# A change to a kernel

A Trainium2 kernel in raw Bass. Each change is traced through the code before it is run; then its result is given, and at the end why.

## The inputs

From the reference program:

~~~python
D_MODEL = 1024
BATCH = 1
SEQ = 256
DEPTH = 2
MIX_WIDTH = D_MODEL
GDN_HEADS = 4
GDN_HEAD_DIM = 128
GDN_WIDTH = GDN_HEADS * GDN_HEAD_DIM
GDN_CONV = 4
GDN_CHUNK = 64
NSA_HEADS = 8
NSA_KV_HEADS = 2
NSA_HEAD_DIM = 64
NSA_WIDTH = NSA_HEADS * NSA_HEAD_DIM
NSA_KV_WIDTH = NSA_KV_HEADS * NSA_HEAD_DIM
CMP_LEN = 32
CMP_STRIDE = 16
CMP_HIDDEN = 2 * NSA_HEAD_DIM
SEL_BLOCK = 64
N_SELECT = 16
WINDOW = 512
Q_BLOCK = 128
ROPE_THETA = 500000.0
ROT_DIM = NSA_HEAD_DIM // 4
D_FF = 2816
N_ADA = 9
NORM_EPS = 1e-6
IN_SIZES = (3 * GDN_WIDTH, GDN_WIDTH, GDN_HEADS, GDN_HEADS,
            NSA_WIDTH, NSA_KV_WIDTH, NSA_KV_WIDTH, NSA_KV_WIDTH,
            NSA_KV_WIDTH, NSA_KV_WIDTH, NSA_KV_WIDTH, 3 * NSA_HEADS)
IN_WIDTH = sum(IN_SIZES)
N_MIXERS = 2
N_META = 16
BLOCK = 128
EPS = 1e-6
NEG_INF = -1e30
FOX_HEADS = 16
FOX_HEAD_DIM = D_MODEL // FOX_HEADS
FOX_IN = 3 * D_MODEL + FOX_HEADS
FOX_FORGET_BIAS = 2.0
HG_HEADS = 8
HG_KEY_DIM = 128
N_GROUPS = 4
TOP_K = 2
def setup_inputs(seed=0):
    out = dict(first_inputs(seed))
    for name, value in second_inputs(seed + 1).items():
        if name != "x":
            out[name + "_2"] = value
    return out
def setup_inputs(seed=0):
    import zlib
    import numpy as np
    out = dict(_drawn_inputs(seed))
    spreads = {}
    factors = {'norm_g': 2.789,
     'gdn_norm_g': 5.031,
     'cmp_pe_k': 4.696,
     'nsa_norm_g': 4.081,
     'fox_norm_2': 3.613,
     'fox_b_f_2': 2.75,
     'fox_q_norm_2': 4.021,
     'fox_k_norm_2': 7.068,
     'hg_norm_2': 3.996,
     'hg_b_f_2': 64.0,
     'hg_lb_logits_2': 2.976,
     'hg_o_norm_2': 14.468,
     'moe_b_grp_2': 23.765,
     'moe_b_rt_2': 16.221,
     'moe_norm_2': 6.003}
    for name, (base, spread) in spreads.items():
        noise = np.random.default_rng([zlib.crc32(name.encode()), seed]).standard_normal(out[name].shape)
        drawn = base * np.exp(spread * noise) if base else spread * noise
        out[name] = jnp.asarray(drawn.astype(out[name].dtype))
    for name, factor in factors.items():
        out[name] = (out[name] * factor).astype(out[name].dtype)
    return out
~~~

## The kernel

This version passes the check below. Parts that the changes do not touch are left out, as marked.

~~~python
import itertools
from contextlib import ExitStack
import numpy as np
import concourse.bass as bass
from concourse import mybir
P = 128
D = 1024
KC = D // P
T1 = 256
META = 16
T2 = T1 + META
DEPTH = 2
# ... lines 13 to 17 left out
W = 64
SLOTS = 2 * T2
# ... lines 20 to 25 left out
RING = 8
# ... lines 27 to 29 left out
KT2 = ((0, META), (META, P), (META + P, P))
# ... lines 31 to 33 left out
HI_RING = 6
# ... lines 35 to 45 left out
CONST, NCONST = layout([("ident", P), ("ones", P), ("invf", 1), ("eps", 1), ("upper", P), ("negrow", T2), ("strict", P),
# ... lines 47 to 55 left out
def stage_list():
    out = [("ada", 0, 0, ADA_FIRST)]
    for l in range(DEPTH):
        out += [("ffn", l, 0), ("mix", l), ("ffn", l, 1)]
    return out + [("final",), ("fox",), ("moe", 0), ("hg",), ("moe", 1)]
# ... lines 61 to 76 left out
    first = MIX_FIRST[l] + sum(MIX_ADA[l][:p])
    return range(first, first + MIX_ADA[l][p]) if p < 6 else ()
def share_slab(l, i, step):
    return 2 + 3 * step + share_past(l, i, step) + (3 if step + 1 < FFN_STEPS else 1)
# ... lines 81 to 86 stand in the diff
        if st[0] == "ada":
            out += [("ada", st[1], s) for s in range(st[2], st[3])]
        elif st[0] == "ffn":
            out += [("gate", st[1], st[2], 0, "pe"), ("up", st[1], st[2], 0, "pe")]
            for s in range(FFN_STEPS):
# ... lines 92 to 95 left out
                out += [("ada", layer, i) for i in range(lo, hi)]
        elif st[0] == "mix":
            for p, i in enumerate(MIX_ORDER):
                out += [("cmpw", st[1], s, "pe") for s in range(2)] if p == 8 else []
                out += [("mixin", st[1], i, "pe")] + [("ada", st[1], n) for n in mix_share(st[1], p)]
# ... lines 101 to 106 left out
        elif st[0] == "moe":
# ... lines 108 to 117 left out
HG_CUT = META + P
# ... lines 119 to 126 left out
def fox_work(n):
    return [(w[0], int(w[1:])) for w in FOX_FILL.get(n, ())]
# ... lines 129 to 138 left out
def releases(plan):
    count = dict(up_done=0, y_done=0, ada_sum=0, proj_done=0, xu=0, xd=0)
    out = []
    for s in plan:
# ... lines 143 to 152 left out
        elif s[0] == "edown":
            name, n = "xd", 1
# ... lines 155 to 161 left out
        elif s[0] == "ada":
# ... lines 163 to 168 left out
def slab_jobs(s):
    return {"mixin": (2, 2, 3, 3, 2, 2, 6, 6, 2, 2, 2, 3, 3, 2), "cmpw": (1, 4), "mixout": (18, 2, 2, 2), "foxout": (10, 2, 2, 2), "hgout": (10, 2, 2, 2),
            "foxin": (2,) * 8 + (3,) * 4,
            "hgin": (2,) * 8 + (3,) * 4 + (2,) * 4}.get(s[0], (2,) * 4)[s[-2]]
def stage_jobs(st):
# ... lines 174 to 195 left out
    elif st[0] == "hg":
        out += [("hq", c, c // 2, c % 2 * P, "act") for c in range(2 * KC)]
        value = lambda t: [("hv", (i, t), 8 + i, 0, "act") for i in range(4)]
        gate = lambda c0: [("hgate", c, 12 + c // 2, c % 2 * P, "act") for c in range(c0, c0 + 4)]
        out += value(0) + value(1) + gate(0) + value(2) + gate(4)
# ... lines 201 to 204 left out
def job_table(stages):
    jobs, read, n = [], [], {"act": 0, "dve": 0}
    for st in stages:
        for j in stage_jobs(st):
            n[j[4]] += 1
            jobs.append(j)
# ... lines 211 to 217 stand in the diff
        h += KC if st[0] != "ada" else 0
        if st[0] == "ffn":
            steps += FFN_STEPS
            out.append(("y_added", KC * (steps // FFN_STEPS)))
        elif st[0] == "moe":
            out.append(("moe_x", MOE_ADDS * (st[1] + 1)))
        elif st[0] in ("mix", "fox", "hg"):
# ... lines 225 to 235 left out
def slab_array(s, a):
    k = s[0]
    part = lambda w, i, at=0: rows(w[:, at + i * COLS:at + (i + 1) * COLS], KC)
    if k == "ada":
# ... lines 240 to 270 left out
def vec_pack(a):
    two = lambda v: np.concatenate([v, v]).reshape(P, 1)
    conv = a["gdn_conv_w"].reshape(DEPTH * 4 * 12, P)
    parts = {
        "c": cols(a["c"][0], KC), "ada_b": cols(a["ada_b"], DEPTH * NADA), "norm_g": cols(a["norm_g"], DEPTH * 3 * KC),
        "final_g": cols(a["final_norm_g"], KC), "conv": conv.T, "gdn_g": a["gdn_norm_g"].T,
        "nsa_g": np.concatenate([two(a["nsa_norm_g"][l]) for l in range(DEPTH)], axis=1),
        "fox_g": cols(a["fox_norm_2"], KC), "qg": two(a["fox_q_norm_2"][0]), "kg": two(a["fox_k_norm_2"][0]),
# ... lines 279 to 290 left out
def const_pack():
    r = np.arange(P)
    q, k = r[:, None], r[None, :]
    out = {"ident": np.eye(P), "ones": np.ones((P, P)), "upper": q <= k, "strict": k < q, "blk64": q // 64 == k // 64}
# ... lines 295 to 332 left out
class Marks:
# ... lines 334 to 340 left out
    def value(self, engine, key):
        return self.noted[engine][key] if self.noted else 1
def build(nc, ap, stages, marks):
    plan = slab_plan(stages)
    free, arrive = releases(plan), arrivals(plan)
    with ExitStack() as ctx:
        sb = lambda name, shape, dt=F32: ctx.enter_context(nc.sbuf_tensor(name, shape, dt))
# ... lines 348 to 355 left out
        sq = sb("sq", [P, KC, T2])
        hid = sb("hid", [P, 2, 2, T2])
# ... lines 358 to 363 left out
        ps = ctx.enter_context(nc.psum_tensor("ps", [P, 8, 512], F32))
        col = lambda name, i=0, n=1: vec[:, VEC[name][0] + i:VEC[name][0] + i + n]
        cst = lambda name, i=0, n=P: const[:, CONST[name][0] + i:CONST[name][0] + i + n]
        ident, ones, upper = cst("ident"), cst("ones"), cst("upper")
# ... lines 368 to 377 left out
        aside = [v.rearrange("p (k n) -> p k n", k=2) for v in
                 (sq.rearrange("p k n -> p (k n)")[:, 0:SLAB], view(21264, SLAB))]
        s = {n: sem(n) for n in (
            "consts", "tables_in", "x_in", "meta_in", "pos_in", "cond_ready", "cond_rows", "cond_wide", "table_ready", "act_chain", "dve_chain",
            "sq_ready", "ss_ready", "rstd_ready", "h_mul", "h_ready", "ada_sum", "w_hi", "w_lo",
            "h_hi", "h_lo",
            "up_done", "silu_done", "hid_done", "y_done", "y_added", "aside_in", "proj_done", "proj_act",
            "proj_dve", "rope_ready", "out_done", "pe_step", "act_step", "dve_step",
            "xu", "xd", "moe_x",
            *(f"{n}{l}" for l in range(2) for n in ("gb_in", "gb_ps", "gb_ready", "gated", "d_up", "d_silu", "d_hid",
                                                    "d_y", "dense_pe", "dense_act", "dense_dve",
                                                    "sparse_pe", "sparse_act", "sparse_dve")))}
        slot_loaded = [sem(f"slot{i}_loaded") for i in range(RING)]
        def slab_here(eng, i):
            slot, value = arrive[i]
            eng.wait_ge(slot_loaded[slot], value)
# ... lines 394 to 401 left out
        def _(sp):
            sp.dma_start(vec[:, 0:VEC_EARLY], ap["vec"][:, 0:VEC_EARLY]).then_inc(s["consts"], 16)
            sp.dma_start(const[:, 0:CONST_EARLY], ap["const"][:, 0:CONST_EARLY]).then_inc(s["consts"], 16)
            sp.dma_start(x[:, :, META:T2], ap["xT"].rearrange("p (k n) -> p k n", k=KC)).then_inc(s["x_in"], 16)
            def load_tables():
                sp.dma_start(x[:, :, 0:META], ap["metaT"].rearrange("p (k n) -> p k n", k=KC)).then_inc(s["meta_in"], 16)
                sp.dma_start(arena[:, 0:T1].bitcast(I32), ap["pos"]).then_inc(s["pos_in"], 16)
                sp.dma_start(vec[:, VEC_EARLY:], ap["vec"][:, VEC_EARLY:]).then_inc(s["tables_in"], 16)
                sp.dma_start(const[:, CONST_EARLY:], ap["const"][:, CONST_EARLY:]).then_inc(s["tables_in"], 16)
            def load(i):
                if i >= RING:
                    name, value = free[i - RING]
                    sp.wait_ge(s[name], value)
                if paired(plan, i):
                    name, value = free[i + 1 - RING]
                    sp.wait_ge(s[name], value)
                    both = ap["slabs"][i:i + 2].rearrange("n p w -> (n p w)").rearrange("(p w) -> p w", p=P)
                    sp.dma_start(ring[:, i % RING:i % RING + 2, :].rearrange("p n w -> p (n w)"), both)\
# ... lines 420 to 422 left out
                sp.dma_start(ring[:, i % RING, 0:w], ap["slabs"][i, :, 0:w]).then_inc(slot_loaded[i % RING], 16)
            edges = list(itertools.accumulate(len(slab_plan([st])) for st in stages))
            moe_at = {at - 6 * NE + 2 + RING: q for q, (at, st) in enumerate(zip(edges, stages)) if st[0] == "moe"}
            for i in range(len(plan)):
                if i in moe_at:
                    q = moe_at[i]
                    sp.wait_ge(s["ss_ready"], sum(r[0] != "ada" for r in stages[:q + 1]))
                    for hh in range(2):
                        sp.dma_start(aside[hh].rearrange("p k n -> p (k n)"), ap["aside"][2 * stages[q][1] + hh])\
                            .then_inc(s["aside_in"], 16)
                if not (i and paired(plan, i - 1)):
                    load(i)
# ... lines 435 to 443 stand in the diff
            def mark(ins, *key):
                marks.put(name(engine), key)
                ins.then_inc(s[name(engine)], 1)
            def await_(other, *key):
                eng.wait_ge(s[name(other)], marks.value(name(other), key))
            return mark, await_
        jobs, job_read = job_table(stages)
# ... lines 451 to 456 stand in the diff
        blocks = [slice(32 * b, 32 * b + 32) for b in range(4)]
        KCMP, HC, VCMP, CB = SMALL + 264, 11108, 11168, 11296
        VB, KBE, KD, DECT, LL, QE, TT, OT, NW, STATE, VN = (11300, 12324, 13348, 14372, 15396, 16420, 17444, 18468,
                                                           19492, 20004, 20516)
# ... lines 461 to 473 left out
        nsa_out = hid.rearrange("p a b n -> p (a b n)")[:, 0:2 * 4 * P].rearrange("p (i n) -> p i n", i=2)
# ... lines 475 to 477 left out
        def taken(eng, q, *key):
            name, value = job_read[job_at[q] + mix_jobs.index(key)]
            eng.wait_ge(s[name], value)
        before = lambda q, e: sum(j[4] == e for j in jobs[:job_at[q]])
# ... lines 482 to 522 left out
        XE, PM, PRQ, ROWS, HTOK, XS, SILE, HTE, HIDE, YSB, GE, GTMP = (2620, 3644, 5276, 5470, 6560, 9632, 14496, 15008,
# ... lines 524 to 528 left out
        POSQ, SLOT, SLQ, GATE = GBC, RT + 392, RT + 398, RT + 404
# ... lines 530 to 532 left out
        def up_at(e, k, hh):
            return (4 * e if e < 2 else 8 + 6 * (e - 2)) + 2 * k + hh
        def down_at(e, hh):
            return (6 + 6 * e if e + 1 < NE else 6 * NE - 4) + hh
# ... lines 537 to 546 left out
        def split_seq(q, st):
            return [i for i in split_slabs if slab_at[q] <= i < slab_at[q + 1]] if st[0] == "ffn" else []
        def norm_of(st):
            if st[0] == "ffn" or st[0] == "mix":
# ... lines 551 to 553 left out
            name, at = {"final": ("final_g", 0), "fox": ("fox_g", 0), "hg": ("hg_g", 0)}.get(st[0], ("moe_g", None))
# ... lines 555 to 558 left out
        def sum_slab(eng, i):
            _, l, at = plan[i]
            slab_here(eng, i)
            wt = ring[:, i % RING, :].rearrange("p (f k) -> p f k", f=2)
# ... lines 563 to 569 left out
        def _(pe):
            trip = [None]
            def w(name, value, per_trip):
                pe.wait_ge(s[name], value if trip[0] is None else trip[0] * per_trip + value)
# ... lines 574 to 577 left out
            def run_jobs(q, st, lo, hi, slab, job, rhs=h, h_at=None, behind=False):
                n = T1 if st[0] == "mix" else T2
                seen = None
                for i, (kind, idx, sl, c0, _) in list(enumerate(stage_jobs(st)))[lo:hi]:
# ... lines 582 to 592 left out
                    wt = slab_view(nth_slab(st, slab, sl))
                    if kind == "cmp":
                        wt = slab_view(nth_slab(st, slab, sl), 16)
# ... lines 596 to 631 left out
                    elif kind in ("vtok", "gba", "fv", "hv"):
# ... lines 633 to 635 left out
                        if kind == "gba":
                            wt = ring[:, nth_slab(st, slab, sl) % RING, 0:KC * 32].rearrange("p (k n) -> p k n", k=KC)
# ... lines 638 to 652 left out
            def pe_l2(q, l, idx, b):
                if idx % 2 == 0:
                    await_("act", q, "sq", idx // 2)
# ... lines 656 to 920 left out
            def hg_scan(q, st, slab, job):
# ... lines 922 to 1000 left out
                for p in range(2):
                    await_("act", q, "hosq", 1 + p)
                    for c in range(4):
                        mm = nc.tensor.matmul(ps[:, p, c * P:(c + 1) * P], ones, sq[:, 4 * p + c, HG_CUT:T2], start=True,
# ... lines 1005 to 1015 left out
            def keep_clock(b, n):
                for _ in range(n):
                    nc.tensor.matmul(bank(b, T2), ident, h[:, 0, 0:T2], start=True, stop=True)
            def unread(b, n):
                for _ in range(n):
                    nc.tensor.matmul(bank(b, T1), ident, const[:, 0:T1], start=True, stop=True)
            def sort_tokens(q, l):
# ... lines 1023 to 1025 left out
                for u in range(3):
                    un = KT2[u][1]
                    mm = nc.tensor.matmul(ps[:, 7, 0:NE], ones[0:un], m3[0:un, u], start=(u == 0), stop=(u == 2))
                mark(mm, q, "count")
                for t in range(3):
                    for u in range(t + 1):
                        un = KT2[u][1]
                        mm = nc.tensor.matmul(ps[:, 6, NE * t:NE * t + NE], (upper if u == t else ones)[0:un], m3[0:un, u],
# ... lines 1034 to 1039 left out
            def gather(q, half, mark_at, wait_at, banks, ks=range(KC)):
# ... lines 1041 to 1043 left out
                for k in ks:
                    wait_at("dve", q, "lo", 2 + 3 * (k // 4))
                    if k - ks[0] >= 4:
                        wait_at("act", q, "xs", half, k - 4)
                    for t, (at, size) in enumerate(KT2):
                        for w, rows_of in enumerate((hi, lo)):
                            mm = nc.tensor.matmul(bank(banks[(k - ks[0]) % 4], T2), rows_of[0:size, t, k * P:(k + 1) * P],
                                                  pm[0:size, t, half * T2:(half + 1) * T2], start=(t == 0 and w == 0),
                                                  stop=(t == 2 and w == 1))
                    mark_at(mm, q, "xs", half, k)
            def slot_rows(q):
                await_("dve", q, "gates")
                for t, (at, size) in enumerate(KT2):
                    for v, c in enumerate((SLQ, SLQ + 1, GATE, GATE + 1)):
                        value = view(c + 2 * t, 1)[0:size].to_broadcast([size, P])
                        mm = nc.tensor.matmul(ps[:, 4 + v, at:at + size], value, ident[0:size, 0:size],
                                              start=True, stop=True)
                return mm
            def sparse_pe(q, l, slab):
                mark2, await2 = stepper("pe", l)
                xe, hte, hide = view(XE, 2, KC, W), view(HTE, 2, 2 * P), view(HIDE, 2, 2, P)
                ysb, ge = view(YSB, 2, 512), view(GE, 2, T2)
                def up_part(e, k):
                    if k == 0:
                        await2("act", "xe", e)
                        if e >= 2:
                            await2("dve", "hte", e - 2)
                    for hh in range(2):
                        slab_here(pe, slab + up_at(e, k, hh))
                    for c in range(4):
                        for hh in range(2):
                            wt = slab_view(slab + up_at(e, k, hh), 4)
                            mm = nc.tensor.matmul(ps[W * hh:W * hh + W, e % 2, :], xe[:, e % 2, 4 * k + c], wt[:, c],
                                                  start=(k == 0 and c == 0), stop=(k == 1 and c == 3))
                    mm.then_inc(s["xu"], 1)
                def turn(e):
                    await2("dve", "hte", e)
                    if e:
                        await2("dve", "hide", e - 1)
# ... lines 1083 to 1085 left out
                def down_part(e):
                    await2("dve", "hide", e)
                    if e:
                        await2("act", "ysb", e - 1)
                    for hh in range(2):
                        if e:
                            slab_here(pe, slab + down_at(e, hh))
                            wt = slab_view(slab + down_at(e, hh), 2)
                        else:
                            pe.wait_ge(s["aside_in"], 32 * (l + 1))
                            wt = aside[hh]
                        for j in range(2):
                            for dh in range(2):
                                mm = nc.tensor.matmul(ps[W * dh:W * dh + W, 3, :], hide[:, e % 2, j, W * hh:W * hh + W],
                                                      wt[:, j, 512 * dh:512 * dh + 512], start=(hh == 0 and j == 0),
# ... lines 1101 to 1108 stand in the diff
                        n = 8 * e + 2 * i
                        if n >= 4:
                            pe.wait_ge(s["moe_x"], MOE_ADDS * l + 2 * (n - 2))
                        for dh in range(2):
                            rows64 = slice(W * dh, W * dh + W)
                            mm = nc.tensor.matmul(ps[:, 4 + 2 * (i % 2) + dh, 0:T2], ysb[rows64, e % 2, i * P:(i + 1) * P],
                                                  ge[rows64, e % 2], start=True, stop=True)
                        mark2(mm, "add", e, i)
                keep_clock(2, 5)
                up_part(0, 0)
                up_part(0, 1)
                mark2(slot_rows(q), "rows")
                for e in range(NE):
# ... lines 1122 to 1141 stand in the diff
                for k in range(KC):
                    pe.wait_ge(s["h_mul"], h_at + k + 1)
                    mm = nc.tensor.matmul(ps[0:36, 4, 0:T2], wr[:, k], h[:, k, 0:T2], start=(k == 0), stop=(k == KC - 1))
                mark(mm, q, "lgt")
                token_rows(q, 0)
                await_("act", q, "lgt")
                for t, at in enumerate((0, META, META + P)):
# ... lines 1149 to 1153 left out
            def dense_pe(q, l, slab):
                steps = 2 * NE
                mark2, await2 = stepper("pe", l, "dense")
                def up(k):
                    ex, hh = divmod(k, 2)
                    for f in range(2):
# ... lines 1160 to 1162 left out
                        for j, b in ((0, 0), (1, 2)):
                            for kk in range(2):
                                i = slab + up_at(ex, kk, hh)
                                if f == 0 and j == 0:
                                    slab_in(i)
                                wt = slab_view(i, 4)
                                for c in range(4):
                                    at = j * STEP + f * P
                                    mm = nc.tensor.matmul(bank(b + f, T2), wt[:, c, at:at + P], h[:, 4 * kk + c, 0:T2],
                                                          start=(kk == 0 and c == 0), stop=(kk == 1 and c == 3))
                        if hh and f:
# ... lines 1174 to 1176 left out
                def down(k):
                    ex, hh = divmod(k, 2)
                    i = slab + down_at(ex, hh)
                    wt = slab_view(i, 2) if ex else aside[hh]
                    w(f"d_hid{l}", 2 * k + 2, 16)
                    if ex:
# ... lines 1183 to 1195 stand in the diff
                        w(f"gb_ready{l}", e, 4)
                    nc.tensor.matmul(bank(6, T2), ones[0:NE], view(GSEL, 2, T2)[0:NE, e % 2], start=True, stop=True)\
                        .then_inc(s[f"gb_ps{l}"], 1)
                def step(k):
# ... lines 1200 to 1204 left out
                for k in range(4, KC):
                    await_("act", q, "xs", 0, k)
                await2("dve", "gt")
# ... lines 1208 to 1229 left out
                with pe.Else():
                    sparse_pe(q, l, slab)
            summed = [0] * (len(stages) + 1)
            norms_before = [sum(r[0] != "ada" for r in stages[:q]) for q in range(len(stages) + 1)]
# ... lines 1234 to 1242 stand in the diff
            def ss_behind(q, c):
                if c % 2 and c >= 3 and q < len(stages):
                    ss_pair(q, (c - 3) // 2)
# ... lines 1246 to 1255 left out
            def up_split(t, i, n, first=False, h_at=None):
                for f in range(2):
# ... lines 1258 to 1260 left out
                    for j in range(2):
# ... lines 1262 to 1264 left out
                        cols = slice(f * P, (f + 1) * P)
# ... lines 1266 to 1271 left out
            def down_split(q, t, i, n, a):
# ... lines 1273 to 1275 left out
                for d in range(KC):
                    cols = slice(d * P, (d + 1) * P)
# ... lines 1278 to 1286 left out
            for q, st in enumerate(stages):
                slab = slab_at[q]
                if st[0] == "ada":
                    spread_cond()
                    for pair in range(4):
                        ss_pair(q + 1, pair)
                    continue
                n, _, shift = norm_of(st)
                for pair in range(summed[q], 4):
                    ss_pair(q, pair)
# ... lines 1297 to 1300 left out
                if st[0] == "ffn":
# ... lines 1302 to 1376 left out
        def _(act):
            chain = [0]
            trip = [None]
            def w(name, value, per_trip):
                act.wait_ge(s[name], value if trip[0] is None else trip[0] * per_trip + value)
# ... lines 1382 to 1385 left out
            def split_hi(i):
                m = split_at[i]
                slab_here(act, i)
                if m >= HI_RING:
                    name, value = free[split_slabs[m - HI_RING]]
                    act.wait_ge(s[name], value)
# ... lines 1392 to 1412 left out
            def mix_task(q, st, i):
# ... lines 1414 to 1417 left out
                if kind in ("qkv", "z"):
                    act.wait_ge(s["proj_done"], j + 1)
                    dst = view(QI, 12, T1 + 3)[:, idx, 3:] if kind == "qkv" else view(ZS, 4, T1)[:, idx]
                    nc.scalar.copy(dst, bank(b, T1)).then_inc(s["proj_act"], 1)
# ... lines 1422 to 1601 left out
            def hg_act(q, job, st):
# ... lines 1603 to 1629 left out
                for t, (at, n) in enumerate(KT2):
# ... lines 1631 to 1693 left out
                    if t == 1:
                        await_("act", q, "ho", 1)
                        mark(nc.scalar.activation(sq[:, :, 0:HG_CUT], ho[:, :, 0:HG_CUT], ACT.Square), q, "hosq", 0)
                for p in range(2):
                    await_("pe", q, "hon", 1 + p)
                    v = sq[:, 4 * p:4 * p + 4, HG_CUT:T2]
# ... lines 1700 to 1703 left out
            def take_sorted(q, half, mark_at, wait_at, banks, ks=range(KC)):
                xs = view(XS, KC, SLOTS + W)
                for k in ks:
                    wait_at("pe", q, "xs", half, k)
                    if half == 1 and k == 0:
                        await_("dve", q, "xpad")
                    mark_at(nc.scalar.copy(xs[:, k, half * T2:(half + 1) * T2], bank(banks[(k - ks[0]) % 4], T2)), q, "xs", half, k)
            def sparse_act(q, l):
                mark2, await2 = stepper("act", l)
# ... lines 1713 to 1719 left out
                def silu_e(e):
                    act.wait_ge(s["xu"], 2 * NE * l + 2 * e + 2)
                    if e >= 2:
                        await2("dve", "hte", e - 2)
                    mark2(nc.scalar.activation(sile[:, e % 2], ps[:, e % 2, 0:STEP], ACT.Silu), "sile", e)
                def take_y(e):
                    act.wait_ge(s["xd"], 2 * NE * l + 2 * e + 2)
                    if e >= 2:
                        await2("pe", "add", e - 2, 3)
                    mark2(nc.scalar.copy(ysb[:, e % 2], ps[:, 3, :]), "ysb", e)
                await_("act", q, "xs", 0, KC - 1)
# ... lines 1731 to 1733 left out
                for e in range(NE):
                    if 2 <= e and e + 1 < NE:
                        silu_e(e + 1)
                    if e == 2:
                        take_sorted(q, 1, mark2, await2, (4, 5, 6, 7), PIECES[2])
                        await2("act", q, "xs", 1, KC - 1)
                    if e + 2 < NE:
                        gather(e + 2)
                    if e < 2:
                        silu_e(e + 1)
                        take_sorted(q, 1, mark2, await2, (4, 5, 6, 7), PIECES[e])
                    take_y(e)
            def route(q, l):
# ... lines 1747 to 1756 left out
                await_("dve", q, "pair")
                mark(nc.scalar.activation(view(PAIR, 3), view(PAIR, 3), ACT.Exp), q, "pair")
            def dense_act(q, l):
                steps = 2 * NE
                mark2, await2 = stepper("act", l, "dense")
                def gates(e):
                    w(f"gb_ps{l}", e + 1, 4)
                    nc.scalar.copy(view(GBC, 2, T2)[:, e % 2], bank(6, T2)).then_inc(s[f"gb_ready{l}"], 1)
                def step(k):
# ... lines 1766 to 1769 left out
                    for f in range(2):
# ... lines 1771 to 1777 left out
                        nc.scalar.activation(sil[:, f, 0:T2], bank(f, T2), ACT.Silu).then_inc(s[f"d_silu{l}"], 1)
                await2("pe", "gt")
# ... lines 1780 to 1797 left out
                    sparse_act(q, l)
            def norm_root(q, n_norm, n):
                if stages[q][0] == "fox":
                    act.wait_ge(s["meta_in"], 16)
# ... lines 1802 to 1810 stand in the diff
            def shifted(st, n_h, n, shift):
                for k in range(KC):
                    act.wait_ge(s["h_mul"], n_h + k + 1)
                    if st[0] == "ffn":
# ... lines 1815 to 1829 left out
            for q, st in enumerate(stages):
                slab = slab_at[q]
                if st[0] == "ada":
# ... lines 1833 to 1838 left out
                if stages[q - 1][0] != "ada":
                    norm_root(q, n_norm, n)
                first = stages[q - 1][0] == "ada"
# ... lines 1842 to 1850 left out
                if st[0] == "ffn":
# ... lines 1852 to 1866 left out
                elif st[0] == "mix":
# ... lines 1868 to 1870 left out
                    def evict(i):
# ... lines 1872 to 1877 left out
                        nc.scalar.copy(dst, bank((job + i) % 4, T1)).then_inc(s["proj_act"], 1)
# ... lines 1879 to 1940 left out
        def _(dve):
            chain = [0]
            trip = [None]
            def w(name, value, per_trip):
                dve.wait_ge(s[name], value if trip[0] is None else trip[0] * per_trip + value)
# ... lines 1946 to 1977 left out
            def y_out(q, st, job, first, n):
                for c in range(KC):
                    dve.wait_ge(s["proj_done"], job + first + c + 1)
                    n = P if st[0] in ("hg", "mix") else n
                    src, xd = bank((job + first + c) % 4, n), x[:, c, T2 - n:T2]
# ... lines 1983 to 1988 left out
            def gdn_gates(q, l):
                ba, u8, sp, na = view(SMALL, 2, 32), view(SMALL + 184, 2, 4), view(SMALL + 192, 2, 4), view(SMALL + 204, 2, 4)
# ... lines 1991 to 1995 left out
                mark(nc.vector.scalar_tensor_tensor(out=sp, in0=u8, scalar=0.0, in1=na, op0=ALU.max, op1=ALU.add), q, "sp")
                await_("dve", q, "sp")
# ... lines 1998 to 2089 left out
            def y_half(q, st, job, lo, hi):
                for c in range(lo, hi):
                    dve.wait_ge(s["proj_done"], job + 45 + c + 1)
                    xd = x[:, c, T2 - T1:T2]
                    nc.vector.scalar_tensor_tensor(out=xd, in0=bank(4 + c % 2, T1), scalar=gate_col(st[1], 1, c), in1=xd,
                                                   op0=ALU.mult, op1=ALU.add).then_inc(s["proj_dve"], 1)
            def gdn(q, l, job):
# ... lines 2097 to 2174 left out
                for t in range(2):
# ... lines 2176 to 2183 left out
                    for c in {0: range(3), 1: range(3, KC)}[t]:
                        dve.wait_ge(s["proj_done"], job + 53 + c + 1)
                        xd = x[:, c, META:META + P]
                        nc.vector.scalar_tensor_tensor(out=xd, in0=ps[:, (7, 5)[c % 2], 0:P], scalar=gate_col(l, 1, c), in1=xd,
                                                       op0=ALU.mult, op1=ALU.add).then_inc(s["proj_dve"], 1)
            def nsa_rope(q, l):
                nqk, tmp = view(NQK, 7, T1), view(RTMP, 2, T1)
                for b in range(4):
                    m = 2 if b < 3 else 1
                    two = lambda t: t.rearrange("p (a n) -> p a n", a=1).to_broadcast([P, m, T1])
# ... lines 2194 to 2285 left out
            def fox_in(q, job, d):
                i = job + fox_job(d)
                dve.wait_ge(s["proj_done"], i + 1)
                nc.vector.tensor_copy(fox_chunk(d), bank(i % 2, T2)).then_inc(s["proj_dve"], 1)
            def fox_half(q, job, c):
                i = job + 28 + c
                dve.wait_ge(s["proj_done"], i + 1)
                nc.vector.tensor_tensor(x[:, c], bank(i % 2, T2), x[:, c], ALU.add).then_inc(s["proj_dve"], 1)
# ... lines 2294 to 2330 left out
            def hg_dve(q, job):
# ... lines 2332 to 2444 left out
                for p, (cs, ts) in enumerate(((slice(0, 8), slice(0, HG_CUT)), (slice(0, 4), slice(HG_CUT, T2)),
                                              (slice(4, 8), slice(HG_CUT, T2)))):
                    await_("act", q, "hon", p)
                    mark(nc.vector.scalar_tensor_tensor(out=ho[:, cs, ts], in0=ho[:, cs, ts], scalar=col("hg_og"),
                                                        in1=sq[:, cs, ts], op0=ALU.mult, op1=ALU.mult), q, "hon", p)
# ... lines 2450 to 2454 left out
            def low_rows(q, g):
# ... lines 2456 to 2458 left out
                cut = slice(4 * half * P, 4 * (half + 1) * P)
# ... lines 2460 to 2471 left out
            def sort_tokens(q, l):
# ... lines 2473 to 2481 left out
                mark(nc.vector.tensor_tensor_scan(starts, ones[:, 0:NE], cnt, 0.0, ALU.mult, ALU.add), q, "ends")
# ... lines 2483 to 2505 left out
                pair, gate = view(PAIR, 3), view(GATE, 3, 2)
                await_("act", q, "gexp")
                mark(nc.vector.tensor_reduce(view(GSUM, 3), view(GEXP, 3, 4), X_AXIS, ALU.add), q, "gsum")
                await_("act", q, "pair")
                await_("dve", q, "gsum")
                mark(nc.vector.scalar_tensor_tensor(out=view(GDEN, 3), in0=pair, scalar=1.0, in1=view(GSUM, 3),
# ... lines 2512 to 2515 left out
                mark(nc.vector.tensor_tensor(gate[:, :, 1], gate[:, :, 0], pair, ALU.mult), q, "gates")
                place(q, 1)
                mark(nc.vector.memset(view(XS, KC, SLOTS + W)[:, :, SLOTS:], 0.0), q, "xpad")
            def sparse_dve(q, l):
                mark2, await2 = stepper("dve", l)
                sile, hte, hide = view(SILE, 2, 2 * P), view(HTE, 2, 2 * P), view(HIDE, 2, 2 * P)
                ge, tmp, rows4 = view(GE, 2, T2), view(GTMP, 2, T2), view(ROWS, 4, T2)
                def hidden_e(e):
                    await2("act", "sile", e)
                    if e >= 2:
                        await2("pe", "turn", e - 2)
                    mark2(nc.vector.tensor_tensor(hte[:, e % 2], ps[:, e % 2, STEP:2 * STEP], sile[:, e % 2], ALU.mult),
                          "hte", e)
                def take_turn(e):
                    await2("pe", "turn", e)
                    if e >= 2:
                        dve.wait_ge(s["xd"], 2 * NE * l + 2 * (e - 1))
                    mark2(nc.vector.tensor_copy(hide[:, e % 2], ps[:, 2, 0:2 * P]), "hide", e)
                def gate_rows(e):
                    if e:
                        await2("dve", "ge", e - 1)
# ... lines 2537 to 2540 left out
                    if e >= 2:
                        await2("pe", "add", e - 2, 3)
                    await2("dve", "gtmp", e, 1)
                    mark2(nc.vector.tensor_tensor(ge[:, e % 2], tmp[:, 0], tmp[:, 1], ALU.add), "ge", e)
# ... lines 2545 to 2567 stand in the diff
                rev = cst("rev", PER_GROUP - n, n).rearrange("p (a n) -> p a n", a=1).to_broadcast([P, 3, n])
                mark(nc.vector.tensor_reduce(top, values, X_AXIS, ALU.max), q, name + "max")
                await_("dve", q, name + "max")
                mark(nc.vector.tensor_tensor(cand, values, wide(top), ALU.is_equal), q, name + "eq")
# ... lines 2572 to 2577 left out
            def route(q, l):
# ... lines 2579 to 2601 left out
                mark(nc.vector.tensor_tensor(view(PAIR, 3), view(EMAX2, 3), view(EMAX1, 3), ALU.subtract), q, "pair")
# ... lines 2603 to 2611 left out
            def dense_dve(q, l):
# ... lines 2613 to 2619 left out
                def gated(k):
                    par = k % 2
                    w(f"gb_ready{l}", k // 2 + 1, 4)
                    for f in range(2):
                        u = 2 * k + f
                        w(f"d_silu{l}", u + 1, 16)
                        nc.vector.tensor_tensor(hid[:, par, f, 0:T2], bank(2 + f, T2), sil[:, f, 0:T2], ALU.mult)\
                            .then_inc(s[f"gated{l}"], 1)
                        w(f"gated{l}", 2 * k + f + 1, 16)
                        nc.vector.tensor_tensor(hid[:, par, f, 0:T2], hid[:, par, f, 0:T2],
# ... lines 2630 to 2643 stand in the diff
                            select_gates((k + 1) // 2 + 1)
                        gated(k + 1)
                    dense_add(k)
                mark2, await2 = stepper("dve", l, "dense")
# ... lines 2648 to 2651 left out
                await2("dve", "og")
# ... lines 2653 to 2676 left out
            def norm(n_norm, n_h, n, scale, shift, out, last):
                if last is not None:
                    for name, value in last:
                        dve.wait_ge(s[name], value)
# ... lines 2681 to 2685 left out
            def split_lo(i):
                dve.wait_ge(s["w_hi"], split_at[i] + 1)
                wt = slab_view(i)
                nc.vector.tensor_tensor(low_view(i), wt, hi_slab(i).bitcast(F32), ALU.subtract)\
                    .then_inc(s["w_lo"], 1)
            def hidden_split(t, n):
                for f in range(2):
                    u = 2 * t + f
                    v, v_hi = hid[:, t % 2, f, 0:n], hid_hi[:, t % 2, f]
# ... lines 2695 to 2709 left out
            def y_add(t, n, gate):
                for d in range(KC):
                    if d % 2 == 0:
                        dve.wait_ge(s["y_done"], KC * t + d + 2)
                    xd = x[:, d, T2 - n:T2]
                    ins = nc.vector.scalar_tensor_tensor(out=xd, in0=ps[:, 3 + d // 2, d % 2 * T1:d % 2 * T1 + n],
                                                         scalar=gate(d), in1=xd, op0=ALU.mult, op1=ALU.add)
# ... lines 2717 to 2741 left out
            for q, st in enumerate(stages):
                if st[0] == "ada":
# ... lines 2744 to 2747 left out
                if st[0] in ("ffn", "mix"):
# ... lines 2749 to 2872 left out
def kernel(**inputs):
    import concourse.bacc as bacc
    from concourse.bass_utils import run_bass_kernel_spmd
    stages = stage_list()
    arrays = host_arrays({k: np.asarray(v) for k, v in inputs.items()}, stages)
    noted = None
    for _ in range(2):
# ... lines 2880 to 2882 left out
        ap["outT"] = nc.dram_tensor("outT", (P, KC * T1), F32, kind="ExternalOutput").ap()
# ... lines 2884 to 2888 left out
~~~

## The check

Each version is built for the chip and then run in the instruction-level simulator with its race detector on. The run must end, and the outputs must be finite and agree with the reference within bounds. A version can fail by a data race, a semaphore race, a deadlock, NaN or inf, wrong values, a read of memory that it has not written, or a refusal by the build. The simulator fills memory that was never written with NaN and refuses most reads of bytes that still belong to an earlier tile.

## Change 1, to the kernel above

~~~diff
--- before.py
+++ after.py
@@ -81,6 +81,8 @@
 FFN_STEPS = F // STEP
 PIECES = (range(0, 3), range(3, 6), range(6, KC))
 MOE_ADDS = 2 * KC * NE
+MOE_LEFT = (6, 4, 2, 0)
+MOE_ORDER = (0, 4, 1, 5, 2, 6, 3, 7)
 def slab_plan(stages):
     out = []
     for st in stages:
@@ -211,7 +213,7 @@
             read.append(("proj_" + j[4], n[j[4]]))
     return jobs, read
 def norm_bank(stages, q):
-    return 0 if stages[q - 1][0] in ("ada", "ffn") else 7
+    return 0 if stages[q - 1][0] in ("ada", "ffn", "moe") else 7
 def x_written(stages):
     out, steps, jobs, dve_jobs, h = [("x_in", 16)], 0, 0, 0, 0
     for st in stages:
@@ -435,9 +437,12 @@
                 if i == RING + 1:
                     load_tables()
             name, value = x_written(stages)[-1]
-            sp.wait_ge(s[name], value)
-            sp.dma_start(ap["outT"].rearrange("p (k n) -> p k n", k=KC), x[:, :, META:T2]).then_inc(s["out_done"], 16)
-            sp.wait_ge(s["out_done"], 16)
+            for i in range(4):
+                sp.wait_ge(s[name], value - MOE_LEFT[i])
+                two = slice(i, i + 5, 4)
+                sp.dma_start(ap["outT"].rearrange("p (k n) -> p k n", k=KC)[:, two], x[:, two, META:T2])\
+                    .then_inc(s["out_done"], 16)
+            sp.wait_ge(s["out_done"], 64)
         def stepper(engine, l=None, path="sparse"):
             eng = {"pe": nc.tensor, "act": nc.scalar, "dve": nc.vector}[engine]
             name = (lambda e: e + "_step") if l is None else (lambda e: f"{path}_{e}{l}")
@@ -451,6 +456,7 @@
         written = x_written(stages)
         bank = lambda i, n=512: ps[:, i, 0:n]
         xs = lambda n: x[:, :, T2 - n:T2]
+        square_pair = lambda q, i: slice(i, i + 5, 4) if stages[q - 1][0] == "moe" else slice(2 * i, 2 * i + 2)
         QI, QO, ZS, NQK, VC, KC2, VT, SMALL = 0, 3108, 6180, 7204, 8996, 9252, 10276, 10788
         UU, PC, LOW, DDC, UC, TC = 0, 1024, 1536, 2048, 2304, 2560
         low_at = lambda lev: view(LOW + 256 * (lev % 2), 8, 32)
@@ -1101,8 +1107,8 @@
                                                       stop=(hh == 1 and j == 1))
                         mm.then_inc(s["xd"], 1)
                 def combine(e):
-                    if e < 2:
-                        await2("act", q, "xs", 1, PIECES[e + 1][-1])
+                    if e < 3:
+                        await2("act", q, "xs", 1, PIECES[e][-1])
                     await2("act", "ysb", e)
                     await2("dve", "ge", e)
                     for i in range(4):
@@ -1122,20 +1128,18 @@
                     if e + 1 < NE:
                         up_part(e + 1, 0)
                     turn(e)
+                    if e:
+                        combine(e - 1)
                     if e + 1 < NE:
                         up_part(e + 1, 1)
                     if e < 3:
                         if e == 0:
                             await2("dve", "rows")
-                        elif e == 1:
-                            await2("act", q, "xs", 1, PIECES[0][-1])
                         else:
-                            pe.wait_ge(s["moe_x"], MOE_ADDS * l + 2 * KC)
+                            pe.wait_ge(s["moe_x"], MOE_ADDS * l + 2 * KC * e)
                         gather(q, 1, mark2, lambda engine, *key: (await2 if engine == "act" else await_)(engine, *key),
                                (4, 5, 6, 7), PIECES[e])
                     down_part(e)
-                    if e:
-                        combine(e - 1)
                 combine(NE - 1)
             def route(q, l, h_at):
                 wr = col("wr", l * KC * 36, KC * 36).rearrange("p (k n) -> p k n", k=KC)
@@ -1183,13 +1187,13 @@
                         slab_in(i)
                     else:
                         pe.wait_ge(s["aside_in"], 32 * (l + 1))
-                    for d in range(KC):
-                        if KC * k + d >= 2:
-                            w("moe_x", MOE_ADDS * l + KC * k + d - 1, 8 * KC)
+                    for i, d in enumerate(MOE_ORDER):
+                        if KC * k + i >= 2:
+                            w("moe_x", MOE_ADDS * l + KC * k + i - 1, 8 * KC)
                         for f in range(2):
-                            mm = nc.tensor.matmul(bank(4 + d % 2, T2), wt[:, f, d * P:(d + 1) * P], hid[:, hh, f, 0:T2],
+                            mm = nc.tensor.matmul(bank(4 + i % 2, T2), wt[:, f, d * P:(d + 1) * P], hid[:, hh, f, 0:T2],
                                                   start=(f == 0), stop=(f == 1))
-                        mm.then_inc(s[f"d_y{l}" if d < KC - 1 else "xd"], 1)
+                        mm.then_inc(s[f"d_y{l}" if i < KC - 1 else "xd"], 1)
                 def spread_gates(e):
                     w(f"gb_in{l}", e + 1, 4)
                     if e:
@@ -1234,9 +1238,10 @@
             def ss_pair(q, pair):
                 n, nb = norm_of(stages[q])[0], norms_before[q]
                 pe.wait_ge(s["sq_ready"], 4 * nb + pair + 1)
-                for k in (2 * pair, 2 * pair + 1):
-                    mm = nc.tensor.matmul(bank(norm_bank(stages, q), n), ones, sq[:, k, 0:n], start=(k == 0),
-                                          stop=(k == KC - 1))
+                two = sq[:, square_pair(q, pair), 0:n]
+                for k in range(2):
+                    mm = nc.tensor.matmul(bank(norm_bank(stages, q), n), ones, two[:, k], start=(pair == 0 and k == 0),
+                                          stop=(pair == 3 and k == 1))
                 if pair == 3:
                     mm.then_inc(s["ss_ready"], 1)
                 summed[q] = pair + 1
@@ -1802,9 +1807,10 @@
                 name, value = written[q]
                 nc.scalar.preload_act_table_set("natural_log_exp_and_others")
                 for i in range(4):
-                    act.wait_ge(s[name], value if name in ("moe_x", "x_in") else value - 6 + 2 * i)
-                    nc.scalar.activation(sq[:, 2 * i:2 * i + 2, 0:n], x[:, 2 * i:2 * i + 2, T2 - n:T2], ACT.Square)\
-                        .then_inc(s["sq_ready"], 1)
+                    left = {"moe_x": MOE_LEFT[i], "x_in": 0}.get(name, 6 - 2 * i)
+                    act.wait_ge(s[name], value - left)
+                    two = square_pair(q, i)
+                    nc.scalar.activation(sq[:, two, 0:n], x[:, two, T2 - n:T2], ACT.Square).then_inc(s["sq_ready"], 1)
                 act.wait_ge(s["ss_ready"], n_norm + 1)
                 link(nc.scalar.activation(rstd[:, 0:n], bank(norm_bank(stages, q), n), ACT.Ln, scale=1.0 / D, bias=eps))
                 nc.scalar.activation(rstd[:, 0:n], rstd[:, 0:n], ACT.Exp, scale=-0.5).then_inc(s["rstd_ready"], 1)
@@ -2545,23 +2551,21 @@
                 def add(e):
                     for i in range(4):
                         await2("pe", "add", e, i)
-                        for dh in range(2):
-                            d = 4 * dh + i
-                            if e:
-                                dve.wait_ge(s["moe_x"], MOE_ADDS * l + 2 * (8 * (e - 1) + 2 * i + dh + 1))
-                            nc.vector.tensor_tensor(x[:, d], ps[:, 4 + 2 * (i % 2) + dh, 0:T2], x[:, d], ALU.add)\
-                                .then_inc(s["moe_x"], 2)
+                        if e:
+                            dve.wait_ge(s["moe_x"], MOE_ADDS * l + 2 * (8 * (e - 1) + 2 * i + 2))
+                        two, b = x[:, i:i + 5:4], 4 + 2 * (i % 2)
+                        nc.vector.tensor_tensor(two, ps[:, b:b + 2, 0:T2], two, ALU.add).then_inc(s["moe_x"], 4)
                 await2("pe", "rows")
                 mark2(nc.vector.tensor_copy(view(ROWS, 4, T2), ps[:, 4:8, 0:T2]), "rows")
                 await2("dve", "rows")
                 hidden_e(0)
                 for e in range(NE):
                     take_turn(e)
+                    if e:
+                        add(e - 1)
                     gate_rows(e)
                     if e + 1 < NE:
                         hidden_e(e + 1)
-                    if e:
-                        add(e - 1)
                 add(NE - 1)
             def first_of(q, name, values, top, cand, index, onehot, n):
                 wide = lambda v: v.rearrange("p (t a) -> p t a", a=1).to_broadcast([P, 3, n])
@@ -2630,14 +2634,14 @@
                                                 view(GBC, 2, T2)[:, k // 2 % 2], ALU.mult)\
                             .then_inc(s[f"d_hid{l}"], 1)
                 def dense_add(k):
-                    for d in range(KC):
-                        if d < KC - 1:
-                            w(f"d_y{l}", (KC - 1) * k + d + 1, 8 * (KC - 1))
+                    for i, d in enumerate(MOE_ORDER):
+                        if i < KC - 1:
+                            w(f"d_y{l}", (KC - 1) * k + i + 1, 8 * (KC - 1))
                         else:
                             w("xd", 2 * NE * l + k + 1, 8)
                         if k:
-                            w("moe_x", MOE_ADDS * l + KC * (k - 1) + d + 1, 8 * KC)
-                        nc.vector.tensor_tensor(x[:, d], bank(4 + d % 2, T2), x[:, d], ALU.add).then_inc(s["moe_x"], 1)
+                            w("moe_x", MOE_ADDS * l + KC * (k - 1) + i + 1, 8 * KC)
+                        nc.vector.tensor_tensor(x[:, d], bank(4 + i % 2, T2), x[:, d], ALU.add).then_inc(s["moe_x"], 1)
                 def step(k):
                     if k + 1 < steps:
                         if (k + 1) % 2 == 0 and (k + 1) // 2 + 1 < NE:
~~~

### Trace

1. The diff in order.
 - `MOE_LEFT`, `MOE_ORDER`: new constants.
 - `norm_bank`: the norm after a "moe" stage sums in PSUM bank 0 instead of 7.
 - SP: four output DMAs of chunk pairs (i, i+4); `out_done` wait 64.
 - `square_pair`: pairs (i, i+4) after moe.
 - PE `combine`: wait on `PIECES[e]` for e<3.
 - PE loop: `combine(e - 1)` moves between `turn(e)` and `up_part(e + 1, 1)`; gather waits change.
 - Dense `down`: chunk order and banks by position i.
 - `ss_pair` and `norm_root`: pairs, flags, `MOE_LEFT` waits.
 - DVE `add`: one two-bank add incrementing `moe_x` by 4; `add(e - 1)` moves after `take_turn(e)`.
 - Dense `dense_add`: same order change.

2. New add operands. `two = x[:, i:i+5:4]` gives chunks i and i+4; for i=3 the slice 3:8:4 gives 3 and 7, inside KC=8. `ps[:, b:b+2, 0:T2]` with b=4 or 6 gives banks 4,5 or 6,7. Both are [128, 2, 272]. `combine` writes half dh to bank `4 + 2 * (i % 2) + dh`, and the old code added it to chunk 4*dh+i, so position dh meets chunk i+4*dh. There is one PSUM input and one SBUF input, the output is SBUF fp32, and every later dimension steps inside a partition. The Trainium skill allows VectorE one PSUM tensor input. Values and legality hold.

3. Counts of `moe_x` in the sparse path. Is any wait short? Each expert adds 4 × 4 = 16 = 2*KC; the total is 16*NE = `MOE_ADDS`. After add (e, i) the value is 16e+4i+4. `combine` waits `2 * (n - 2)`, n = 8e+2i, thus 16e+4i-4: exactly the add two turns before, the last reader of that bank pair. For e=0, i=2 that is 4; for e=1, i=0 it is 12, the add of (0,2), which read banks 4,5. The DVE's own wait is 16(e-1)+4i+4, the previous expert's add on the same two chunks. No bank or chunk is reused early.

4. Bank use between gathers and combines. PE at e=0: gather pieces 0..2 into banks 4,5,6 after "rows". At e=1: `combine(0)` waits ACT's copy of piece 2, so banks 4 to 6 are free; then gather(1) waits `2 * KC * e` = 16, which is all of add(0). That also replaces the removed wait on `PIECES[0][-1]`, which `combine(0)` has already made on this same queue. At e=2: `combine(1)` waits piece 5; gather(2) waits 32, all of add(1). At e=3: `combine(2)` waits piece 7, gathered at e=2. `combine(3)` needs no piece wait. Each gather has at most three pieces, so its internal k-4 wait does not arise.

5. Can the new order form a cycle? Trip e=1: PE `combine(0)` needs ysb 0 (ACT, after `down_part(0)` of trip 0), piece 2 (ACT, before that `take_y`) and ge 0 (DVE, trip 0). DVE `take_turn(1)` needs turn 1, which PE issues just before `combine(0)`; then add(0) follows. PE `up_part(2, 1)` and gather(1) come next; gather(1) needs add(0), already reachable. ACT takes silu(2) after `up_part(2, 1)`, then the pieces of gather(1), then `take_y(1)`. `silu_e(2)` needs hte 0 only. `down_part(1)` needs hide 1 and ysb 0.
 Trip e=2: PE needs xe 3 (ACT queued it at e=1 before silu(2)), hte 2 for `turn(2)` (DVE trip 1, after add(0) and `gate_rows(1)`), ysb 1 for `combine(1)`. ACT: silu(3) after `up_part(3, 1)`, then piece 2, then gather(4). PE's `up_part(4, 0)` at e=3 needs xe 4, later than all of those.
 The last trip: `turn(NE-1)`, `combine(NE-2)`, `down_part`, then `combine(NE-1)`, matched by `add(NE - 1)`. DVE `gate_rows(e)` waits add (e-2, 3), made in trip e-1. No cycle.

6. Buffers whose guards depend on order. `ysb[e%2]` is rewritten after "add" e-2,3; `ge` likewise; bank 3 waits ysb e-1 in `down_part`; bank 2 waits hide e-1 in `turn`. These waits remain named by key, so moving `combine` does not weaken them. Slab consumption stays up(e+1,0), up(e+1,1), down(e), since `combine` uses no slab.

7. Dense path. Position i runs 0..7 with d = 0,4,1,5,2,6,3,7. PE and DVE both use bank 4+i%2 and the same order. PE waits KC*k+i-1, the add two positions before; `d_y` counts seven per k, and position 7 goes to `xd`. Across k, position 0 waits KC*k-1, the position-6 add in bank 4. DVE waits KC*(k-1)+i+1, the previous add on that d. Consistent.

8. Early squares and output. Does `value - MOE_LEFT[i]` ever pass before its pair is finished? Sparse values at the end are T-12, T-8, T-4, T for pairs 0 to 3. T-6 is met at T-4 (pairs 0,1,2 done), T-4 likewise covers pair 1, T-2 is met at T. Dense values rise by 1: T-6 follows chunks 0,4; T-4 follows 1,5; T-2 follows 2,6. Safe in both. The final DMAs use the same waits, cover every chunk once (0,4 … 3,7), and 4 × 16 = 64 is the full count. An intermediate `out_done` value is never tested.

9. Squares write `sq`, and `aside[0]` lies in `sq`. PE reads it only for expert 0 (`if e: … else: wt = aside[hh]`; dense `if ex else aside[hh]`). By T-6 the PE has signalled matmuls of the last expert, long after; matmuls complete in program order by the Trainium skill. Closed.

10. Bank 0 for the norm of hg. Its last readers before that norm, in the sparse path, are ACT silu and DVE `hidden_e` of an expert in bank e%2. `turn(NE-1)` awaits hte NE-1, and each hte awaits its sile, so both reads are over before `ss_pair`. Dense: `down` awaits `d_hid` 2k+2, behind `gated` and silu. While sums fill bank 0, DVE adds read banks 4 to 7, so no bank collision. The start flag is on pair 0, k=0 and the stop flag on pair 3, k=1. Sum order over chunks changes only rounding. The Ln read in ACT uses the same `norm_bank`, and h follows rstd before hg projections. Lines 1297 to 1300, which might use another bank there, are left out.

11. Weighing. Every traced count agrees in both branches, and the trips advance without a cycle. The riskiest new access is the bank-0 sum and the early Square beside adds still running; `await2("dve", "hte", e)` in `turn` closes the first, and the T-6 wait on disjoint chunks closes the second. The forecast is a pass, with the left-out lines around the hg norm as the remaining doubt.

Verdict before the run: it passes the check (chance of passing: 83 in 100).

### Result

The version passed the check. It also gave the right result on a Trainium2 chip.

## Why change 1 passed

A near version failed with a data race:

~~~text
PsumBankConflict: PSUM bank conflict (core 0): PE WRITE(ps) and the earlier DVE READ(ps) both use PSUM bank 7, partitions 0-31, and nothing orders them: the earlier instruction is DVE instruction #2253 and engine PE is only synchronized with DVE instructions through #2252.
Prior Instruction I-30017 : DVE TensorTensor out=[dt.float32@x_set+816:[[2176, 128], [1088, 2], [1, 272]]] in=[dt.float32@ps_set+3072:[[4096, 128], [512, 2], [1, 272]], dt.float32@x_set+816:[[2176, 128], [1088, 2], [1, 272]]] op=AluOpType.add  update:S[moe_x]+=4
[cut]
~~~

From that version to this one:

~~~diff
--- before.py
+++ after.py
@@ -214,5 +214,5 @@
     return jobs, read
 def norm_bank(stages, q):
-    return 0 if stages[q - 1][0] in ("ada", "ffn") else 7
+    return 0 if stages[q - 1][0] in ("ada", "ffn", "moe") else 7
 def x_written(stages):
     out, steps, jobs, dve_jobs, h = [("x_in", 16)], 0, 0, 0, 0
~~~

The weak point is the norm of "hg", which now begins before the adds of the preceding "moe" stage have ended. With `MOE_LEFT = (6, 4, 2, 0)` and adds that raise `moe_x` by 4, ACT's waits for T-6 and T-4 both pass at T-4. Pairs 0 and 1 are then squared while add i=3 is still to finish. `ss_pair` waits only on `sq_ready`, so PE may sum at that time.

Add i=3 reads `ps[:, b:b + 2, 0:T2]` with b = 6, that is banks 6 and 7. `norm_bank` with "moe" in its tuple sends the sums to bank 0, which no add touches. Bank 0's own readers have ended, because `turn` awaits "hte" and each "hte" awaits "sile".

The near version returned 7. Its message names the pair: `ps_set+3072` is 6 × 512, banks 6 and 7, and `x_set+816` is 3 × 272, chunks 3 and 7. PE was ordered only through #2252, likely add i=2. The message gives the rule; the PSUM page of the Trainium skill likewise forbids two engines on one bank and quadrant.

Before the change bank 7 was safe, since ACT waited for the full `moe_x` before its first square.

The trace in hindsight. Step 10 decided it: the sums use bank 0 "While sums fill bank 0, DVE adds read banks 4 to 7". Step 8 supplied the timing that makes this matter, with T-6 met at T-4. Recounted, the `moe_x` waits of steps 3 and 7, the pieces of step 4 and the values of step 8 agree with the code. One clause of step 3 is too wide: the add is not always "the last reader of that bank pair", since before `combine(1)` and `combine(2)` ACT's copies of gathered pieces read banks 4 and 5 after the adds; the piece waits of step 4 cover those reads. Step 10 rested on lines left out around the norm in "hg"; it named lines 1297 to 1300 itself. Its dense chain, silu to `gated` to `d_hid` to `down`, is printed. The result settles, for the simulated run and one chip run, the doubt about those hg lines. Which branches those runs took is not printed.

To carry over. When a wait on a running count is loosened so that a later stage starts before the last adds finish, list the PSUM banks those adds still read and check that the early stage's matmuls write none of them.
